# A change to a kernel

A Trainium2 kernel in raw Bass. Each change is traced through the code before it is run; then its result is given, and at the end why.

## The inputs

From the reference program:

~~~python
D_MODEL = 1024
BATCH = 1
SEQ = 512
DEPTH = 2
BRANCH_WIDTH = D_MODEL // 2
N_BRANCH = 3
POOL_WINDOWS = (2, 4, 8, 16)
POOL_GROUPS = len(POOL_WINDOWS)
POOL_WIDTH = BRANCH_WIDTH
POOL_GROUP_DIM = POOL_WIDTH // POOL_GROUPS
DA_HEAD_DIM = 64
DA_WIDTH = BRANCH_WIDTH
DA_HEADS = DA_WIDTH // (2 * DA_HEAD_DIM)
Q_BLOCK = 128
REL_BUCKETS = 32
REL_MAX_DIST = 128
RW_WIDTH = BRANCH_WIDTH
RW_HEAD_DIM = 64
RW_HEADS = RW_WIDTH // RW_HEAD_DIM
DECAY_RANK = 64
ICLR_RANK = 64
GATE_RANK = 128
RW_LOW = 2 * DECAY_RANK + 2 * ICLR_RANK + GATE_RANK
RW_SHIFT_WIDTH = 3 * RW_WIDTH + RW_LOW
RW_SPLITS = [RW_WIDTH, 2 * RW_WIDTH, 3 * RW_WIDTH,
             3 * RW_WIDTH + 2 * DECAY_RANK, 3 * RW_WIDTH + 2 * DECAY_RANK + 2 * ICLR_RANK]
GN_EPS = 64e-5
IN_SPLITS = [POOL_WIDTH, POOL_WIDTH + DA_WIDTH, POOL_WIDTH + 2 * DA_WIDTH,
             POOL_WIDTH + 3 * DA_WIDTH, POOL_WIDTH + 3 * DA_WIDTH + RW_SHIFT_WIDTH]
D_FF = 4 * D_MODEL
LN_EPS = 1e-5
CHUNK = 64
def setup_inputs(seed=0):
    out = dict(first_inputs(seed))
    for name, value in second_inputs(seed + 1).items():
        if name != "x":
            out[name + "_2"] = value
    return out
def setup_inputs(seed=0):
    import zlib
    import numpy as np
    out = dict(_drawn_inputs(seed))
    spreads = {}
    factors = {'ln0_b': 3.257,
     'pool_scale': 7.962,
     'da_lambda': 3.238,
     'da_subln_g': 8.0,
     'rw_w2': 8.0,
     'rw_a0': 8.0,
     'rw_a2': 2.734,
     'rw_k_k': 8.0,
     'rw_k_a': 8.0,
     'rw_r_k': 2.992,
     'rw_gn_g': 8.0,
     'rw_gn_b': 8.0,
     'b_gate': 8.0,
     'ln1_b': 3.347,
     'ln2_b': 3.345,
     'g_mix_2': 8.0,
     'b_in_2': 6.667,
     'qn_a_2': 8.0,
     'kn_a_2': 8.0,
     'qn_b_2': 8.0,
     'kn_b_2': 8.0,
     'rel_bias_2': 8.0,
     'g_ffn_2': 6.36}
    for name, (base, spread) in spreads.items():
        noise = np.random.default_rng([zlib.crc32(name.encode()), seed]).standard_normal(out[name].shape)
        drawn = base * np.exp(spread * noise) if base else spread * noise
        out[name] = jnp.asarray(drawn.astype(out[name].dtype))
    for name, factor in factors.items():
        out[name] = (out[name] * factor).astype(out[name].dtype)
    return out
~~~

## The kernel

This version passes the check below. Parts that the changes do not touch are left out, as marked.

~~~python
from contextlib import ExitStack
import math
import numpy as np
import concourse.bass as bass
from concourse import mybir
F32 = mybir.dt.float32
I32 = mybir.dt.int32
F32R = mybir.dt.float32r
ALU = mybir.AluOpType
ACT = mybir.ActivationFunctionType
AX = mybir.AxisListType
P = 128
S = 512
D = 1024
L = 2
TT = S // P
DT = D // P
RING = 2
UNIT = 4096
MODS = 6 * DT
MOD_SLOTS = 4
EARLY_GATES = 6
ALPHA = (2.0 * L) ** 0.25
LN_EPS = 1e-5
KAPPA = math.exp(-0.5)
GN_EPS = 64e-5
ROOT_GUESS = float(0x5f3759df)
POOL_WINDOWS = (2, 4, 8, 16)
PAD = 8
DH = 4
CH = 64
NC = S // CH
PAIRS = 4
GROUPS = 2 * PAIRS
AHEAD = 3
NSMALL = 1160
LEVELS = (2, 4, 8, 16, 32)
OFFSET = 12
AHEAD_BEATS = 7
UP_PIECE = 75
GU_PIECE = 56
HEAD = 4
ZT = 15
Z_ORDER = (4, 5, 6, 7, 12, 13, 14, 0, 1, 2, 3, 8, 9, 10, 11)
# ... lines 45 to 47 left out
TOPK = 128
TOP_STEPS = TOPK // 8 + 2
TOP_EARLY = 4
HQ = 8
NEG = -1.0e30
TAKEN = -3.0e38
EPS2 = 1e-6
INDEX_SCALE = (64 ** -0.5) * (8 ** -0.5)
UNITS1 = 35
UNITS2 = 31
X_LO = 27504
W_HI = X_LO + 4096
ARENA = W_HI + 4096 + 1000
UNITS = L * (UNITS1 + UNITS2)
def columns(spec):
    at, out = 0, {}
    for name, n in spec:
        out[name] = (at, at + n)
        at += n
    return out, at
CONST, NCONST = columns([
# ... lines 69 to 79 left out
def constants():
    c = np.zeros((P, NCONST), np.float32)
    def put(name, a):
        c[:a.shape[0], CONST[name][0]:CONST[name][0] + a.shape[1]] = a
# ... lines 84 to 95 left out
    put("level0", np.vstack([np.hstack([low(m) | one for m in LEVELS])] * 2))
    put("level1", np.vstack([np.hstack([low(m).T | one for m in LEVELS])] * 2))
    put("keep", np.ones((P, 1)) * (np.arange(S) % CH != 0))
    edges = []
    for side in (np.arange(PAD), np.arange(S - PAD, S)):
        for w in POOL_WINDOWS:
            hi, lo = np.minimum(side + w - w // 2, S), np.maximum(side - w // 2, 0)
            edges.append(1.0 / (hi - lo))
    put("edge", np.ones((P, 1)) * np.concatenate(edges)[None])
    theta = np.float32(500000.0) ** (-np.arange(0, 16, 2, dtype=np.float32) / np.float32(16))
    put("freq", np.ones((P, 1)) * theta[None].astype(np.float32))
    return c
def rel_buckets():
    rel = np.arange(-(S - 1), S)
    n = np.abs(rel)
    starts = [8, 12, 16, 23, 32, 46, 64, 91]
    large = 7 + sum((n >= s).astype(int) for s in starts)
    return np.where(rel > 0, 16, 0) + np.where(n < 8, n, np.minimum(large, 15))
def beats_of(g):
    j, d = g // 2, g % 2
    b0, b1 = ((0, 1), (2, 3))[d]
    turned = [("v_rows", j, (6,))] if d == 0 else []
    out = [[("prep", g, (b0, b1))], [], [("prep_w", g, ())], [], [("prep_a", g, ())], [], [("prep_b", g, ()), ("prep_ar", g, ())],
           [("gram", g, 0, (b0, b1))], [("gram", g, 1, (b0, b1)), ("unit", g, ())], [("turned", g, 0, (6,))] + turned,
           [("x0", g, (b0,)), ("turned", g, 1, (b1,))], [("turned", g, 2, (6,))]]
    for n in range(len(LEVELS)):
        last = n == len(LEVELS) - 1
        banks_a, banks_x, banks_t = (b0,), (b0,) if n else (6,), (b0,) if n == 0 or last else (6,)
        out += [[("inv_a", g, n, banks_a)] + ([("r0", g, (6,))] if last else []),
                ([] if last else [("inv_x", g, n, banks_x)]) + [("inv_t", g, n, banks_t)]]
    out += [[("wu", g, (b0, b1))], [("mq", g, (b0, b1))], [("oo", g, ())]]
    out += [[("link", g, i, (4 + i % 2,) if i < NC - 1 else ())] for i in range(NC)]
    if g == GROUPS - 1:
        out[-2].append(("ring_back", ()))
    if d:
        out[-1].append(("y_out", j, (7,)))
    return out
def steps_first(layer):
    out = []
    def add(name, *args, banks=()):
        out.append((name, args, banks))
    flip = 0
    add("pack_load")
    if layer == 0:
# ... lines 140 to 160 left out
    def project_one(name, i):
        nonlocal flip
        add(name, i, banks=((1, 5, 2, 6)[i] if i < HEAD else flip % 2,))
        flip += 1
    def project(name, n):
        for i in range(n):
            project_one(name, i)
# ... lines 168 to 268 left out
        last = tt == TT - 1
# ... lines 270 to 299 left out
        def of(*what):
            names = {"split": lambda n: ("split", (n,)), "qa": lambda n: ("qa_tile", (n,)), "out": lambda n: ("rows_out", ("qa", n))}
            return [names.get(name, lambda n: (name, (0, n)))(n) for name, n in what]
# ... lines 303 to 318 left out
def totals(steps, uses):
    times, banks = {}, [0] * 8
    for name, args in steps:
        times[name] = times.get(name, 0) + 1
    for which in uses.values():
        for b in which[0]:
            if b != "power":
                banks[b] += 1
    return times, banks, sum("power" in which[0] for which in uses.values())
def out_steps(add):
    add("out_open", 0, banks=(0, 1, 2, 3))
    for i in range(4):
        add("out", 0, i)
    add("out_open", 1, banks=(4, 5, 6, 7))
def down_steps(add, tiles):
    add("down_open", banks=tuple(range(8)))
    for m in range(tiles):
        if m == tiles // 2:
            add("next", 1)
        if m + AHEAD < tiles:
            add("hid_split", m + AHEAD)
        if m < (tiles - 1) // 4 * 4:
            add("down", m)
def tile_pieces(name, unit, n, args=()):
    return [((name, *args, i), unit + i // 4, DT, (0, DT), (i % 4 * P, i % 4 * P + P), ((name, *args, i), 0)) for i in range(n)]
def row_pieces(name, unit, args=(), width=512):
    return [((name, *args, i), unit, DT, (2 * i, 2 * i + 2), (0, width), None if i < 3 else ((name + "_open", *args), TT - 1))
            for i in range(4)]
def branch_pieces(n, unit):
    return [(("branch", n, 2 * j), unit, 4, (0, 4), (256 * j, 256 * j + 256), (("branch", n, 2 * j + 1), 0)) for j in range(4)]
def down_pieces(unit, tiles):
    last = (tiles - 1) // 4 * 4
    return [(("down", m) if m < last else ("down_last", 0), unit + m // 4, 4, (m % 4, m % 4 + 1), (0, D), None)
            for m in range(tiles)]
def first_pieces():
    out = tile_pieces("z", 0, ZT) + tile_pieces("u", 4, 4) + tile_pieces("q", 5, 4) + tile_pieces("k", 6, 4) + row_pieces("v", 7)
    for n in range(3):
        out += tile_pieces("gate", 8 + 3 * n, DT, (n,)) + branch_pieces(n, 10 + 3 * n)
    out += row_pieces("out", 17, (0,)) + tile_row_pieces(18)
    assert len(out) == UP_PIECE
    return out + tile_pieces("up", 19, FT1) + down_pieces(27, FT1)
def tile_row_pieces(unit):
    return [(("out_tile", 0), unit, DT, (2 * i, 2 * i + 2), (0, 512), (("out_open", 1), TT - 1)) for i in range(4)]
def with_splits(steps, pieces, floors, heads, placed=0):
    at = {(name,) + args: n for n, (name, args, _) in enumerate(steps)}
    first = [at[piece[0]] for piece in pieces]
    before, floor = {}, 0
    if ("split", placed - 1) not in at:
        steps = [("split", (p,), ()) for p in range(placed)] + steps
        at = {(name,) + args: n for n, (name, args, _) in enumerate(steps)}
# ... lines 369 to 374 left out
def number(steps):
    used, out, uses_of = {}, [], {}
    for name, args, banks in steps:
        uses = []
        for b in banks:
            uses.append(used.get(b, 0))
            used[b] = used.get(b, 0) + 1
        out.append((name, args))
        uses_of[(name,) + args] = (banks, uses)
    return out, uses_of
def steps_second():
    out = []
    def add(name, *args, banks=()):
        out.append((name, args, banks))
    def rows_of(name):
        add("rows_open", name, banks=(4, 5, 6, 7))
        for i in range(4):
            add("rows", name, i)
        for tt in range(TT):
            add("rows_out", name, tt)
# ... lines 395 to 404 left out
    def turns_of(name, n, banks=(2, 3)):
        for c in range(n):
            add("rows_T", name, c, banks=(banks[c % len(banks)],))
    rest = [(name, i, tt) for name in ("qb", "kb", "vb") for i in range(4) for tt in range(TT)]
    def more(n):
        for name, i, tt in rest[:n]:
            if (i, tt) == (0, 0):
                add("rows_open", name, banks=(4, 5, 6, 7))
            add(*(("rows", name, i) if tt == 0 else ("rows_more", name, i, tt)))
            if i == 3:
                add("rows_out", name, tt)
            if (i, tt) == (3, TT - 1):
                add("bias", name)
        del rest[:n]
# ... lines 419 to 527 left out
        last = tt == TT - 1
# ... lines 529 to 556 left out
def build(nc, stream, x_in, consts, pack1, ln_rows, edge1, pack2, edge2, pos, c_in, ada, out):
    ctx = ExitStack()
    def sbuf(name, cols, dt=F32, rows=P):
        return ctx.enter_context(nc.sbuf_tensor(name, [rows, cols], dt))
    def placed(name, cols):
        at = -(-nc.sbuf_base // 32) * 32
        return sbuf(name, cols), at
    def float32r_over(name, at, start, cols):
        return nc.alloc_sbuf_tensor_at(name, [P, cols], F32R, offset=at + 4 * start)
# ... lines 566 to 574 left out
    banks_all = ctx.enter_context(nc.psum_tensor("banks", [P, 8 * 512], F32))
    bank = [banks_all[:, 512 * b:512 * b + 512] for b in range(8)]
    def across(b):
        return banks_all[:, 512 * b + 256:512 * b + 768]
    def C(name, rows=P, first=0):
        a, b = CONST[name]
        return const[first:first + rows, a:b]
    def rows_tiles(t):
        return t[:, :].rearrange("p (k s) -> p k s", k=DT)
# ... lines 584 to 586 left out
    def tiny(n):
        small_at[0] += n
        assert small_at[0] <= NSMALL
        return small[:, small_at[0] - n:small_at[0]]
    def sem(name):
        return ctx.enter_context(nc.semaphore(name))
# ... lines 593 to 600 left out
    bank_full = [sem(f"bank{b}_full") for b in range(8)]
    bank_free = [sem(f"bank{b}_free") for b in range(8)]
# ... lines 603 to 609 left out
    def unit_of(ring_, n, k):
        s_ = n % RING
        return ring_[:, s_ * UNIT:(s_ + 1) * UNIT].rearrange("p (k c) -> p k c", k=k)
# ... lines 613 to 621 left out
    merged_lo = sem("merged_lo")
    def pair_product(out_, left, right, start, stop):
        first = nc.tensor.matmul(out_, left[1], right[0], start=start, stop=False)
        low = nc.tensor.matmul(out_, left[0], right[1], start=False, stop=False)
        return first, low, nc.tensor.matmul(out_, left[0], right[0], start=False, stop=stop)
# ... lines 627 to 631 left out
        def __init__(self, eng, before):
            self.eng, self.before = eng, before
        def wait_ge(self, s_, value):
            value += self.before.get(s_.name, 0)
            if value > 0:
                self.eng.wait_ge(s_, value)
        def drain(self):
            return self.eng.drain()
        def dma_start(self, *args, **kw):
            return self.eng.dma_start(*args, **kw)
    class Feed:
        def __init__(self, base, pieces, hid_, tiles, pairs, heads):
            self.base, self.pieces, self.hid, self.tiles, self.pairs = base, pieces, hid_, tiles, pairs
            self.heads = {first + i: (memory, i) for first, memory in heads.items() for i in range(HEAD)}
            self.at = {}
            for p, piece in enumerate(pieces):
                self.at.setdefault(piece[0], p)
            self.down = len(pieces) - tiles
            self.counted = {}
            for p, piece in enumerate(pieces):
                if piece[5] is None:
                    self.counted[p] = len(self.counted) + 1
        def unit(self, p):
            return self.pieces[p][1]
        def raw(self, p, memory=ring):
            _, unit, k, (r0, r1), (c0, c1), _ = self.pieces[p]
            return unit_of(memory, self.base + unit, k)[:, r0:r1, c0:c1]
        def wait_loaded(self, eng, unit):
            eng.wait_ge(slot_loaded[(self.base + unit) % RING], 16 * ((self.base + unit) // RING + 1))
        def hi(self, p):
            _, _, _, (r0, r1), (c0, c1), _ = self.pieces[p]
            memory, at_ = self.heads.get(p, (hi_ring, p % 4))
            a = memory[:, at_ * 1024:at_ * 1024 + (r1 - r0) * (c1 - c0)]
            return a.rearrange("p (k c) -> p k c", k=r1 - r0)
        def held_before(self, p):
            if p in self.heads:
                return None
            p -= 4
            p -= 4 if p in self.heads else 0
            return p if p >= 0 else None
        def weights(self, p):
            return self.hi(p), self.raw(p, ring_r)
        def hid_pair(self, m):
            a = self.pairs[:, (m % 4) * 1024:(m % 4 + 1) * 1024]
            return a[:, 0:512], a[:, 512:1024]
        def wait_used(self, eng, uses, p):
            if self.pieces[p][5] is None:
                eng.wait_ge(piece_used, self.counted[p])
            else:
                step, i = self.pieces[p][5]
                eng.wait_ge(bank_full[uses[step][0][i]], uses[step][1][i] + 1)
    def feed_scalar(act, feed, name, n, uses, hid_done):
        if name == "split":
            if n == 0 or feed.unit(n) != feed.unit(n - 1):
                feed.wait_loaded(act, feed.unit(n))
            if n >= 4 and feed.held_before(n) is not None:
                feed.wait_used(act, uses, feed.held_before(n))
            nc.scalar.activation(feed.hi(n), feed.raw(n), ACT.Copy).then_inc(split_hi, 1)
        else:
            if n >= 4:
                feed.wait_used(act, uses, feed.down + n - 4)
            hid_done(n)
            nc.scalar.activation(feed.hid_pair(n)[0], feed.hid[:, n, :], ACT.Copy).then_inc(hid_hi, 1)
    def feed_gpsimd(pool, feed, n):
        pool.wait_ge(split_hi, n + 1)
        nc.gpsimd.tensor_tensor(feed.raw(n, ring_r), feed.raw(n), feed.hi(n).bitcast(F32), ALU.subtract).then_inc(split_lo, 1)
    def feed_vector(dve, feed, n):
        dve.wait_ge(hid_hi, n + 1)
        hi, lo = feed.hid_pair(n)
        nc.vector.tensor_tensor(lo, feed.hid[:, n, :], hi.bitcast(F32), ALU.subtract).then_inc(hid_lo, 1)
    def feed_product(pe, feed, p, out_, begin, right, col=0, part=None, tokens=slice(0, S)):
        if not part:
            pe.wait_ge(split_lo, p + 1)
        release = begin(feed.unit(p))
        w = feed.weights(p)
        k = w[0].shape[1]
        for t in range(k) if part is None else range(2 * part, 2 * part + 2):
            first, _, last = pair_product(out_, [a[:, t, col:col + P] for a in w], [a[:, t, tokens] for a in right],
                                       t == 0, t == k - 1)
            if release and t == 0:
                first.then_inc(weights_used, 1)
        return last
    def feed_rows(pe, feed, p, i, banks, left, begin):
# ... lines 715 to 717 left out
        for tt in range(TT):
# ... lines 719 to 725 left out
            if i == 3:
                last.then_inc(bank_full[banks[tt]], 1)
        if i < 3:
            last.then_inc(piece_used, 1)
    def feed_row_tile(pe, feed, p, tt, left, begin, turned=()):
        for i in range(4):
            if i % 2 == 0:
# ... lines 733 to 738 left out
            for t in range(2):
                first, _, last = pair_product(bank[4 + tt][:, :], [a[:, 2 * i + t, tt * P:(tt + 1) * P] for a in left],
                                              [a[:, t, :] for a in w], i == 0 and t == 0, i == 3 and t == 1)
                if release and t == 0:
                    first.then_inc(weights_used, 1)
        last.then_inc(bank_full[4 + tt], 1)
    def feed_row_part(pe, feed, p, i, tt, b, left, begin):
        if tt == 0:
# ... lines 747 to 754 left out
        if i == 3:
            last.then_inc(bank_full[b], 1)
        elif tt == TT - 1:
            last.then_inc(piece_used, 1)
    def feed_down(pe, feed, name, n, uses, begin):
        last_unit = (feed.tiles - 1) // 4 * 4
        if name == "down_open":
            return
        if name == "down":
# ... lines 764 to 767 left out
            for half in range(2):
                for tt in range(TT):
# ... lines 770 to 773 left out
                    if release:
                        first.then_inc(weights_used, 1)
                        release = False
            last.then_inc(piece_used, 1)
            return
        for half in ((1,) if name == "down_rest" else (0,) if n == TT - 1 else (0, 1)):
            for m in range(last_unit, feed.tiles):
# ... lines 781 to 787 left out
                if release:
                    first.then_inc(weights_used, 1)
            last.then_inc(bank_full[n + 4 * half], 1)
        if n == TT - 1 and half == 1:
            low.then_inc(weights_used, 1)
    def chain(eng, step):
        n = 0
        def link(ins):
            nonlocal n
            ins.then_inc(step, 1)
            n += 1
            eng.wait_ge(step, n)
        return link
    def drained(eng, uses, *step, only=None):
        for i, (b, n) in enumerate(zip(*uses[step])):
            if b != "power" and only in (None, i):
                eng.wait_ge(bank_free[b], n + 1)
    def meet(eng, k):
        if k:
            eng.drain().then_inc(engines_done, 1)
            eng.wait_ge(engines_done, 4 * k)
    def region(start, tiles, cols=S):
        return arena[:, start:start + tiles * cols].rearrange("p (t c) -> p t c", t=tiles)
    pack = arena[:, 0:NPACK1]
    def K(name, i=0, n=None):
        a, b = PACK1[name]
        return pack[:, a + i:(b if n is None else a + i + n)]
# ... lines 815 to 817 left out
    def chunks(a, n):
        return a.rearrange("p (c a t) -> p c a t", c=NC, a=n)
    ARI = [arena[:, free + 1536 * n:free + 1536 * n + 1536].rearrange("p (a t) -> p a t", a=3) for n in range(3)]
    V = [arena[:, a_:a_ + 512].rearrange("p (q e k) -> p q e k", q=4, e=2) for a_ in (16744, 17256)]
    BB = [arena[:, a_:a_ + 1024].rearrange("p (a t) -> p a t", a=2) for a_ in (17768, 18792)]
    X, XT, T1 = [[arena[:, a_ + 512 * d:a_ + 512 * d + 512].rearrange("p (b t) -> p b t", b=8) for d in range(2)]
                 for a_ in (19816, 20840, 21864)]
    GM = [ring[:, 3072 * d:3072 * d + 3072].rearrange("p (q e b a t) -> p q e b a t", q=4, e=2, b=2, a=3) for d in range(2)]
    WU = [ring[:, 6144 + 1024 * d:7168 + 1024 * d].rearrange("p (q e a t) -> p q e a t", q=4, e=2, a=2) for d in range(2)]
    AR0 = [arena[:, a_:a_ + 1024].rearrange("p (q e a t) -> p q e a t", q=4, e=2, a=2) for a_ in (22888, W_HI)]
    QM = [chunks(arena[:, a_:a_ + 1024], 2) for a_ in (W_HI + 1024, W_HI + 2048)]
# ... lines 829 to 889 left out
    exp_done = sem("exp_done")
    prob_ready = sem("prob_ready")
    o_scaled = sem("o_scaled")
    merged_ready = sem("merged_ready")
    x_ready = sem("x_ready")
    roots_ready = sem("roots_ready")
    hid_ready = sem("hid_ready")
    lam_exp = sem("lam_exp")
    lam_sum = sem("lam_sum")
    HALVES = [(a, b) for a in range(2) for b in range(2)]
    def halves(g):
        return 17 * (g // 2) + 9 * (g % 2)
    def side(i):
        return slice(64 * i, 64 * i + 64)
    def wide(name, level):
        return name == "inv_t" and level in (0, len(LEVELS) - 1) or name in ("inv_a", "inv_x") and level > 0
    def first_tensor(pe, k_, layer, uses):
        feed = feed1[layer]
        seen = {}
        def mm(out_, lhsT, rhs, start, stop):
            return nc.tensor.matmul(out_, lhsT, rhs, start=start, stop=stop)
        def take(b, n):
            pe.wait_ge(bank_free[b], n)
        def begin(n):
            if n in seen:
                return False
            seen[n] = True
            feed.wait_loaded(pe, n)
            return n > 0 and n not in (3, 4)
        def step(name, *args):
            banks, use = uses[(name,) + tuple(args)]
            if name == "opened":
                meet(pe, k_)
            if name == "z_half":
# ... lines 924 to 927 left out
                elif args[0] == 0:
                    for turned in (0, 4):
                        pe.wait_ge(bank_free[turned], 2 - TT)
                feed_product(pe, feed, feed.at["z", args[0]], bank[b][:, 0:S // 2], begin, x_pair, tokens=slice(0, S // 2))
            elif name in ("z", "u", "q", "k"):
# ... lines 933 to 964 left out
                    ins = nc.tensor.transpose(bank[b][0:8, tt * P:(tt + 1) * P], power[:, tt * 8:tt * 8 + 8], C("ident"))
                ins.then_inc(bank_full[b], 1)
            elif name == "kk_scale":
                j, b = args[0], banks[0]
                take(b, use[0])
                drained(pe, uses, "kk_turn")
                mm(bank[b][:, :], C("expand", 8)[:, j * P:(j + 1) * P], temp[0:8, 4, :], True, True).then_inc(bank_full[b], 1)
            elif name == "v_rows":
                j, b = args[0], banks[0]
# ... lines 974 to 976 left out
                    ins = nc.tensor.transpose(bank[b][:, q * P:(q + 1) * P], z[:, 8 + j, q * P:(q + 1) * P], C("ident"))
                ins.then_inc(bank_full[b], 1)
            elif name == "prep":
# ... lines 980 to 983 left out
                for which, b, n in ((0, banks[0], use[0]), (1, banks[1], use[1])):
                    take(b, n)
                    h = slice(64 * d, 64 * d + 64)
                    w = K(("w2", "a2")[which])[h, j * P:(j + 1) * P]
                    mm(bank[b][:, :], w, z[h, 12 + which, :], True, True).then_inc(bank_full[b], 1)
            elif name == "gram":
                g, n = args
                A, B = ARI[g % 3], BB[g % 2]
                if n == 0:
                    pe.wait_ge(prep_ab, g + 1)
                for b, m in zip(banks, use):
                    take(b, m)
                for i in range(2):
                    for part in range(2):
                        for p_, e in HALVES:
                            c = 4 * n + 2 * i + p_
                            ins = mm(bank[banks[e]][side(p_), (2 * i + part) * P:(2 * i + part + 1) * P],
                                     B[side(e), part, c * CH:(c + 1) * CH], A[side(e), 0:2, c * CH:(c + 1) * CH],
                                     True, True)
                            if (i, part, p_) == (1, 1, 1):
                                ins.then_inc(bank_full[banks[e]], 1)
            elif name == "turned":
                g, which = args
                b = banks[0]
                take(b, use[0])
                for q in range(4):
                    src = ARI[g % 3][:, 0, q * P:(q + 1) * P] if which == 0 else BB[g % 2][:, which - 1, q * P:(q + 1) * P]
                    ins = nc.tensor.transpose(bank[b][:, q * P:(q + 1) * P], src, C("ident"))
                ins.then_inc(bank_full[b], 1)
            elif name in ("x0", "r0", "inv_a", "inv_x", "inv_t"):
                g, d = args[0], args[0] % 2
                for b, m in zip(banks, use):
                    take(b, m)
                if name == "x0":
                    pe.wait_ge(first_done, g + 1)
                elif name == "r0":
                    drained(pe, uses, "gram", g, 1)
                    drained(pe, uses, "v_rows", g // 2)
                elif name != "inv_a":
                    drained(pe, uses, "inv_a", g, args[1])
                    if args[1]:
                        drained(pe, uses, "inv_t", g, args[1] - 1)
                elif args[1]:
                    drained(pe, uses, "inv_x", g, args[1] - 1)
                else:
                    drained(pe, uses, "x0", g)
                level = args[1] if len(args) > 1 else 0
                for q in range(4):
                    for e in range(2):
                        for p_ in range(2):
                            n, straight, crossed = 2 * q + e, side(p_), side(p_ ^ e)
                            h = crossed if level and name in ("inv_x", "inv_t") else straight
                            to = crossed if name == "inv_a" and level or name == "inv_t" and level < len(LEVELS) - 1 else straight
                            left, right = {"x0": (XT[d][h, n, :], C("ident2")[h]), "r0": (GM[d][h, q, e, 1, 0, :], V[g // 2 % 2][h, q, e, :]),
                                           "inv_a": (GM[d][h, q, e, 0, 0, :], X[d][h, n, :]), "inv_x": (XT[d][h, n, :], T1[d][h, n, :]),
                                           "inv_t": (T1[d][h, n, :], XT[d][h, n, :])}[name]
                            at = (4 * e + q if wide(name, level) else n) * CH
                            to = across(banks[0])[to, at:at + CH] if wide(name, level) else bank[banks[0]][to, at:at + CH]
                            ins = mm(to, left, right, True, True)
                ins.then_inc(bank_full[banks[0]], 1)
            elif name == "wu":
                g, d = args[0], args[0] % 2
                for b, m in zip(banks, use):
                    take(b, m)
                drained(pe, uses, "turned", g, 0)
                drained(pe, uses, "r0", g)
                drained(pe, uses, "inv_t", g, len(LEVELS) - 1)
                for q in range(4):
                    for e in range(2):
                        for p_ in range(2):
                            h = side(p_)
                            ins = mm(bank[banks[q // 2]][h, (q % 2 * 2 + e) * P:(q % 2 * 2 + e + 1) * P], XT[d][h, 2 * q + e, :],
                                     AR0[d][h, q, e, :, :].rearrange("p a t -> p (a t)"), True, True)
                    if q % 2:
                        ins.then_inc(bank_full[banks[q // 2]], 1)
            elif name == "mq":
                g, d = args[0], args[0] % 2
                for b, m in zip(banks, use):
                    take(b, m)
                drained(pe, uses, "wu", g)
                drained(pe, uses, "turned", g, 1)
                for q in range(4):
                    for e, p_ in HALVES:
                        ins = mm(bank[banks[p_]][side(e), q * P:(q + 1) * P], WU[d][side(p_), q, e, 0, :],
                                 GM[d][side(p_), q, e, 0, 1:3, :].rearrange("p a t -> p (a t)"), True, True)
                        if (q, e) == (3, 1):
                            ins.then_inc(bank_full[banks[p_]], 1)
            elif name == "oo":
                g, d, j = args[0], args[0] % 2, args[0] // 2
                (y_bank,), (y_use,) = uses[("y_out", j)]
                if d == 0:
                    take(y_bank, y_use)
                drained(pe, uses, "turned", g, 2)
                drained(pe, uses, "wu", g)
                for p_ in range(2):
                    h = side(p_)
                    pe.wait_ge(halves_done, halves(g) + p_)
                    for q in range(4):
                        c = 2 * q + p_
# ... lines 1083 to 1121 left out
            elif name == "gn_mean":
                j, b = args[0], banks[0]
                take(b, use[0])
                drained(pe, uses, "y_out", j)
                mm(bank[b][:, :], C("ones_head"), yc[:, j, :], True, True).then_inc(bank_full[b], 1)
            elif name == "gn_out":
                j = args[0]
# ... lines 1129 to 1133 left out
                pe.wait_ge(yc_bonus, j + 1)
                mm(bank[banks[1]][:, :], C("ones_head"), temp[:, 5, :], True, True).then_inc(bank_full[banks[1]], 1)
                take(banks[2], use[2])
                pe.wait_ge(low_ready, 1)
                mm(bank[banks[2]][:, :], K("g2", j * P, P), z[:, 14, :], True, True).then_inc(bank_full[banks[2]], 1)
            elif name == "pool_mix":
                g, b = args[0], banks[0]
                take(b, use[0])
                pe.wait_ge(mixed_ready, g + 1)
                mm(bank[b][:, :], K("pool_w", g * P, P), u_pad[:, g, PAD:PAD + S], True, True).then_inc(bank_full[b], 1)
            elif name == "att_qk":
                n = args[0]
# ... lines 1146 to 1160 left out
                    ins = nc.tensor.transpose(bank[banks[0]][:, kt * P:(kt + 1) * P], prob[n % 4][:, 0, kt * P:(kt + 1) * P], C("ident"))
# ... lines 1162 to 1178 left out
                    ins = nc.tensor.transpose(bank[b][:, qt * P:(qt + 1) * P], o_tok[:, qt, h * P:(h + 1) * P], C("ident"))
# ... lines 1180 to 1211 left out
                        ins = nc.tensor.transpose(bank[b][:, k * P:(k + 1) * P], x_tok[:, tt, (4 * i + k) * P:(4 * i + k + 1) * P], C("ident"))
# ... lines 1213 to 1230 left out
    def last_read(act):
        act.wait_ge(bank_full[2 * TT - 1], 0)
    def normed(layer, which, tt):
        return ((which + 1) % 3 if layer == 0 else which) * TT + tt + 1
    def turn_scalar(act, tt, banks, use):
        for i in range(2):
            act.wait_ge(bank_full[banks[i]], use[i] + 1)
            nc.scalar.activation(x_pair[0][:, 4 * i:4 * i + 4, tt * P:(tt + 1) * P],
                                 bank[banks[i]][:, :].rearrange("p (k s) -> p k s", k=4), ACT.Copy).then_inc(turned_hi, 1)
    def turn_vector(dve, tt, banks, turned):
        here = slice(tt * P, (tt + 1) * P)
        for i in range(2):
            dve.wait_ge(turned_hi, turned + i + 1)
            nc.vector.tensor_tensor(x_pair[1][:, 4 * i:4 * i + 4, here], bank[banks[i]][:, :].rearrange("p (k s) -> p k s", k=4),
                                    x_pair[0][:, 4 * i:4 * i + 4, here].bitcast(F32), ALU.subtract).then_inc(bank_free[banks[i]], 1)
    def first_scalar(act, k_, layer, uses, link):
        feed = feed1[layer]
        def filled(b, n):
            act.wait_ge(bank_full[b], n + 1)
        def f(out_, in_, func, **kw):
            return nc.scalar.activation(out_, in_, func, **kw)
        def step(name, *args):
# ... lines 1253 to 1305 left out
                    f(temp[:, i, :], bank[banks[i]][:, :], ACT.Tanh, scale=0.5,
                      bias=half_w0[:, col:col + 1]).then_inc(bank_free[banks[i]], 1)
            elif name == "prep_a":
                g = args[0]
                d = g % 2
                act.wait_ge(prep_sum, g + 1)
                total = temp[:, 2, :].rearrange("p (c t) -> p c t", c=NC)[:, :, CH - 1 if d == 0 else 0]
                f(decay_end[g % 4], total, ACT.Exp, scale=-KAPPA)
                f(temp[:, 4, :], temp[:, 2, :], ACT.Exp, scale=-KAPPA)
                link(f(temp[:, 3, :], temp[:, 3, :], ACT.Exp, scale=-KAPPA))
                f(temp[:, 2, :], temp[:, 2, :], ACT.Exp, scale=KAPPA).then_inc(prep_exp, 1)
            elif name == "turned":
                g, which = args
                d = g % 2
                filled(b, n)
                out_ = AR0[d][:, :, :, 0, :] if which == 0 else GM[d][:, :, :, which - 1, 2, :]
                f(out_, bank[b][:, :].rearrange("p (q e k) -> p q e k", q=4, e=2), ACT.Copy).then_inc(bank_free[b], 1)
            elif name in ("inv_x", "inv_t") and wide(name, args[1]):
                filled(b, n)
                f((XT if name == "inv_t" else X)[args[0] % 2].rearrange("p (q e) t -> p e q t", e=2),
                  across(b).rearrange("p (e q t) -> p e q t", e=2, q=4), ACT.Copy).then_inc(bank_free[b], 1)
            elif name in ("x0", "inv_x", "inv_t"):
                filled(b, n)
                f((XT if name == "inv_t" else X)[args[0] % 2], bank[b][:, :].rearrange("p (b t) -> p b t", b=8), ACT.Copy)\
                    .then_inc(bank_free[b], 1)
            elif name == "r0":
                filled(b, n)
                f(AR0[args[0] % 2][:, :, :, 1, :], bank[b][:, :].rearrange("p (q e k) -> p q e k", q=4, e=2), ACT.Copy)\
                    .then_inc(bank_free[b], 1)
            elif name == "wu":
                for i in range(2):
                    filled(banks[i], use[i])
                    f(WU[args[0] % 2][:, 2 * i:2 * i + 2, :, :, :].rearrange("p q e a t -> p (q e a t)"), bank[banks[i]][:, :], ACT.Copy)\
                        .then_inc(bank_free[banks[i]], 1)
            elif name == "link" and banks:
                g, i = args
                d, c = g % 2, (i, NC - 1 - i)[g % 2]
                filled(b, n)
                f(state[:, d, (i + 1) % 2, :], bank[b][:, 0:CH], ACT.Copy, scale=decay_end[g % 4][:, c:c + 1]).then_inc(bank_free[b], 1)
            elif name == "y_out":
                filled(b, n)
                f(yc[:, args[0], :], bank[b][:, :], ACT.Copy).then_inc(bank_free[b], 1)
            elif name == "gn":
                for j in range(PAIRS):
                    drained(act, uses, "gn_mean", j)
                    f(temp[:, j, :], yc[:, j, :], ACT.Square).then_inc(yc_squared, 1)
            elif name == "u":
                i = args[0]
# ... lines 1354 to 1438 left out
    def load_late(act):
        b = CONST["ident"][1]
        act.dma_start(pack, pack1[0:P, :]).then_inc(pack_loaded, 16)
        act.dma_start(const[:, b:], consts[:, b:]).then_inc(const_loaded, 16)
    def load_chunk(act, layer, j):
        at_ = (layer * MODS + j) * P
        act.dma_start(mod_slot[j % MOD_SLOTS], ada[at_:at_ + P, :]).then_inc(mod_loaded[j % MOD_SLOTS], 16)
# ... lines 1446 to 1470 left out
    def first_vector(dve, k_, layer, uses, link):
        feed = feed1[layer]
        V = nc.vector
        def filled(b, n):
            dve.wait_ge(bank_full[b], n + 1)
        def again(b, n):
            dve.wait_ge(bank_free[b], n + 1)
        def cols(ap, n, k):
            return ap.rearrange("p (c t) -> p c t", c=n)
        def step(name, *args):
# ... lines 1481 to 1534 left out
                    link(V.tensor_copy(cols(ARI[n][:, 2, :], NC, CH), C("ident2").unsqueeze(1).to_broadcast([P, NC, CH])))
# ... lines 1536 to 1577 left out
            elif name == "prep_ar":
# ... lines 1579 to 1582 left out
                A = ARI[g % 3]
# ... lines 1584 to 1594 left out
            elif name == "unit":
# ... lines 1596 to 1600 left out
                link(V.tensor_tensor(low_t, low_t, C("ident2").unsqueeze(1).to_broadcast([P, 8, CH]), ALU.add))
                V.tensor_tensor(XT[d], low_t, up.unsqueeze(1).to_broadcast([P, 8, CH]), ALU.mult).then_inc(first_done, 1)
            elif name == "inv_a":
                g, lev = args
# ... lines 1605 to 1612 left out
            elif name == "mq":
                g, d = args[0], args[0] % 2
                for p_ in range(2):
                    dve.wait_ge(bank_full[banks[p_]], use[p_] + 1)
                    V.tensor_tensor(QM[d].rearrange("p (q two) a t -> p q two a t", two=2)[:, :, p_, :, :],
                                    bank[banks[p_]][:, :].rearrange("p (q a t) -> p q a t", q=4, a=2),
                                    ARI[g % 3][:, 1:3, :].rearrange("p a (q two t) -> p q two a t", q=4, two=2)[:, :, p_, :, :], ALU.add).then_inc(bank_free[banks[p_]], 1)
            elif name == "gn_mean":
                j = args[0]
# ... lines 1622 to 1659 left out
            elif name == "pool_mix":
# ... lines 1661 to 1665 left out
                A, B, U = pool_tmp[:, 0, :], pool_tmp[:, 1, :], u_pad[:, g, :]
# ... lines 1667 to 1673 left out
                F = (A, B, A, B)[g]
# ... lines 1675 to 1788 left out
    def K2(name, i=0, n=None):
        a, b = PACK2[name]
        return pack_b[:, a + i:(b if n is None else a + i + n)]
# ... lines 1792 to 1818 left out
    def gate2_at(k, dt):
        return gates2_early[dt] if k == 0 and dt < EARLY_GATES else gates2[:, dt, :]
    def rel2_at(h):
        return rel2[:, (h + HQ // 2) % HQ, :]
# ... lines 1823 to 1867 left out
    LATE = ("qb", "kb", "vb")
    staged_order = ["qa", "qi", "misc", "qb", "kb"]
    HEADS_LATE = ("qb", "kb")
    def stage_use(uses, name):
        return [("rows_open", name)]
    ROWS = {"qa": (0, 512), "qi": (512, 512), "misc": (2560, 200), "qb": (1024, 512), "kb": (1536, 512), "vb": (2048, 512)}
    TWO_PI = (6.28125, 0.0019350051879882812, 2 * math.pi - 6.28125 - 0.0019350051879882812)
    ROUND = 12582912.0
    def setup_scalar(act):
        act.wait_ge(angles_ready, 1)
        nc.scalar.activation(rope_cs, angle, ACT.Sin)
    def setup_vector(dve, link):
        V = nc.vector
# ... lines 1881 to 1893 left out
    def second_tensor(pe, k_, layer, uses):
        feed = feed2[layer]
        seen = {}
        def mm(out_, lhsT, rhs, start, stop):
            return nc.tensor.matmul(out_, lhsT, rhs, start=start, stop=stop)
        def take(b, n):
            pe.wait_ge(bank_free[b], n)
        def begin(n):
            if n in seen:
                return False
            seen[n] = True
            feed.wait_loaded(pe, n)
            return n > 0
        def step(name, *args):
# ... lines 1908 to 1915 left out
                    ins = nc.tensor.transpose(bank[b][:, c * P:(c + 1) * P], gt_wide[:, c, :], C("ident"))
# ... lines 1917 to 1924 left out
                        ins = nc.tensor.transpose(bank[banks[i]][:, k * P:(k + 1) * P], src, C("ident"))
# ... lines 1926 to 1948 left out
                    ins = nc.tensor.transpose(bank[b][:, tt * P:(tt + 1) * P], src, C("ident"))
# ... lines 1950 to 1959 left out
            elif name == "s_qk":
# ... lines 1961 to 1968 left out
                queries = (q2T, k2T)[a][hh, h // 2, qt * P:(qt + 1) * P]
                mm(bank[b][:, 0:(qt + 1) * P], queries, keys, True, True).then_inc(bank_full[b], 1)
            elif name == "s_tr":
                a, i = args
# ... lines 1973 to 1976 left out
                    ins = nc.tensor.transpose(bank[b][:, kt * P:(kt + 1) * P], prob2[a][:, i % 4, kt * P:(kt + 1) * P], C("ident"))
# ... lines 1978 to 1997 left out
                    ins = nc.tensor.transpose(bank[b][:, c * P:(c + 1) * P], y_rows[:, qt % 2, c * P:(c + 1) * P], C("ident"))
# ... lines 1999 to 2043 left out
    def second_scalar(act, k_, layer, uses, link):
        feed = feed2[layer]
        def f(out_, in_, func, **kw):
            return nc.scalar.activation(out_, in_, func, **kw)
        def step(name, *args):
# ... lines 2049 to 2052 left out
            def filled(b_=None, n_=None):
                act.wait_ge(bank_full[b if b_ is None else b_], (n if b_ is None else n_) + 1)
# ... lines 2055 to 2145 left out
            elif name == "s_turn":
# ... lines 2147 to 2150 left out
                if a == 0:
                    f(y2_value[:, :, here], turned, ACT.Copy).then_inc(bank_free[b], 1)
                else:
                    f(y2_hi[1][:, :, here], turned, ACT.Copy).then_inc(branch_hi, 1)
                if a == 0 and qt == TT - 1:
                    act.dma_start(arena[:, 13104:15152], edge2[layer * P:(layer + 1) * P, HQ // 2 * S:HQ * S]).then_inc(rel_loaded_2, 16)
# ... lines 2157 to 2213 left out
    def second_vector(dve, k_, layer, uses, link):
        feed = feed2[layer]
        V = nc.vector
        def power_of(proj):
            return power_kb if proj == "kb" else power
        def again(b_, n_):
            dve.wait_ge(bank_free[b_], n_ + 1)
# ... lines 2221 to 2225 left out
            def filled(b_=None, n_=None):
                dve.wait_ge(bank_full[b if b_ is None else b_], (n if b_ is None else n_) + 1)
# ... lines 2228 to 2483 left out
    phases, before = [], {}
    for k in range(2 * L):
        first, layer = k < L, k % L
        steps, uses = steps_first(layer) if first else steps_second()
# ... lines 2488 to 2490 left out
    def perform(eng, first_program, second_program, *extra):
        programs = [(first_program if first else second_program)(Side(eng, begun), k, layer, uses, *extra)
                    for k, (first, layer, _, _, uses, begun) in enumerate(phases)]
        for k, phase in enumerate(phases):
            for name, args in phase[3]:
                if name != "next":
                    programs[k](name, *args)
                elif k + 1 < len(phases):
                    for early, its_args in phases[k + 1][2][args[0]]:
                        programs[k + 1](early, *its_args)
    block = ctx.enter_context(nc.Block())
    @block.sync
    def _(sp):
        for tt in range(TT):
            sp.dma_start(x_tok[:, tt, :], x_in[tt * P:(tt + 1) * P, :]).then_inc(x_loaded[tt], 16)
        with sp.Fori(0, UNITS // RING) as r:
            for s_ in range(RING):
                sp.wait_ge(weights_used, r * RING + (s_ + 1))
                sp.dma_start(ring[:, s_ * UNIT:(s_ + 1) * UNIT],
                             stream[bass.ds(r * (RING * P) + s_ * P, P), :]).then_inc(slot_loaded[s_], 16)
    @block.tensor
    def _(pe):
        pe.sem_inc(weights_used, RING)
        perform(pe, first_tensor, second_tensor)
    @block.scalar
    def _(act):
        a, b = CONST["ident"]
        act.dma_start(const[:, a:b], consts[:, a:b]).then_inc(ident_loaded, 16)
        act.dma_start(rows, ln_rows[2 * L * P:(2 * L + 1) * P, :]).then_inc(rows_loaded, 16)
        act.dma_start(pos_i[:, :], pos).then_inc(aux_loaded, 16)
        perform(act, first_scalar, second_scalar, chain(act, act_step))
        act.wait_ge(out_stored, 16 * TT)
    @block.gpsimd
    def _(pool):
        nc.gpsimd.memset(half_minus, -0.5).then_inc(setup_done, 1)
        pool.wait_ge(setup_done, 1)
        perform(pool, first_gpsimd, second_gpsimd)
    @block.vector
    def _(dve):
        perform(dve, first_vector, second_vector, chain(dve, dve_step))
    ctx.close()
def unit_rows(w, width):
    k = w.shape[0] // P
    u = np.zeros((P, UNIT // width, width), np.float32)
    u[:, :k, :w.shape[1]] = w.reshape(k, P, w.shape[1]).transpose(1, 0, 2)
    return u.reshape(P, UNIT)
def columns_of(v):
    return v.reshape(-1, P).T
# ... lines 2539 to 2553 left out
def first_pack(i, l):
    lam_init = 0.8 - 0.6 * math.exp(-0.3 * l)
    rep = lambda a: np.broadcast_to(a.reshape(1, -1), (P, a.size))
    parts = [i["rw_w2"][l].reshape(P, 512), i["rw_a2"][l].reshape(P, 512), i["rw_g2"][l], rep(i["da_lambda"][l]), np.full((P, 1), lam_init, np.float32),
             np.full((P, 1), 1.0 - lam_init, np.float32)]
    for name in ("pool_scale", "b_gate", "rw_mu_prev", "rw_mu_next", "rw_w0", "rw_a0", "rw_k_k", "rw_k_a", "rw_r_k",
                 "rw_gn_g", "rw_gn_b", "da_subln_g"):
        parts.append(columns_of(i[name][l].reshape(-1)))
    parts.append(i["pool_w"][l].transpose(1, 0, 2).reshape(P, 512))
    return np.concatenate(parts, axis=1).astype(np.float32, copy=False)
# ... lines 2564 to 2581 left out
def second_pack(i, l):
    rep = lambda a: np.broadcast_to(a.reshape(1, -1), (P, a.size))
    b, ada = i["b_in_2"][l], i["b_ada_2"][l]
    parts = [rep(b[0:512]), rep(b[640:1152]), rep(b[1224:2760]), rep(np.concatenate([b[512:640], b[1152:1224]]))]
    parts += [rep(i[n][l]) for n in ("qn_a_2", "kn_a_2")]
    parts += [columns_of(np.tile(i[n][l], 2)) for n in ("qn_b_2", "kn_b_2")]
    parts += [columns_of(ada), columns_of(i["g_mix_2"][l]), columns_of(i["g_ffn_2"][l]), columns_of(b[2760:])]
    return np.concatenate(parts, axis=1)
def second_biases(i, l):
    apart = np.arange(P)[:, None] - np.arange(S)[None, :] + S - P
    return i["rel_bias_2"][l][:, np.clip(apart, -63, 256) + 63].transpose(1, 0, 2).reshape(P, HQ * S)
def kernel(**inputs):
# ... lines 2594 to 2623 left out
    for name, a in arrays.items():
        a = arrays[name] = np.ascontiguousarray(a)
        t[name] = nc.dram_tensor(name, a.shape, mybir.dt.from_np(a.dtype), kind="ExternalInput").ap()
    t["out"] = nc.dram_tensor("out", (S, D), F32, kind="ExternalOutput").ap()
# ... lines 2628 to 2632 left out
~~~

## The check

Each version is built for the chip and then run in the instruction-level simulator with its race detector on. The run must end, and the outputs must be finite and agree with the reference within bounds. A version can fail by a data race, a semaphore race, a deadlock, NaN or inf, wrong values, a read of memory that it has not written, or a refusal by the build. The simulator fills memory that was never written with NaN and refuses most reads of bytes that still belong to an earlier tile.

## Change 1, to the kernel above

~~~diff
--- before.py
+++ after.py
@@ -116,12 +116,12 @@
     b0, b1 = ((0, 1), (2, 3))[d]
     turned = [("v_rows", j, (6,))] if d == 0 else []
     out = [[("prep", g, (b0, b1))], [], [("prep_w", g, ())], [], [("prep_a", g, ())], [], [("prep_b", g, ()), ("prep_ar", g, ())],
-           [("gram", g, 0, (b0, b1))], [("gram", g, 1, (b0, b1)), ("unit", g, ())], [("turned", g, 0, (6,))] + turned,
-           [("x0", g, (b0,)), ("turned", g, 1, (b1,))], [("turned", g, 2, (6,))]]
+           [("gram", g, 0, (b0, b1))], [("gram", g, 1, (b0, b1)), ("unit", g, ())], [("turned", g, 0, (b0,))] + turned,
+           [("x0", g, (b0,)), ("turned", g, 1, (b1,))], [("turned", g, 2, (6,)), ("r0", g, (b0,))]]
     for n in range(len(LEVELS)):
         last = n == len(LEVELS) - 1
-        banks_a, banks_x, banks_t = (b0,), (b0,) if n else (6,), (b0,) if n == 0 or last else (6,)
-        out += [[("inv_a", g, n, banks_a)] + ([("r0", g, (6,))] if last else []),
+        banks_a, banks_x, banks_t = (b0,), (b0,) if n else (6,), (6,) if n else (b0,)
+        out += [[("inv_a", g, n, banks_a)],
                 ([] if last else [("inv_x", g, n, banks_x)]) + [("inv_t", g, n, banks_t)]]
     out += [[("wu", g, (b0, b1))], [("mq", g, (b0, b1))], [("oo", g, ())]]
     out += [[("link", g, i, (4 + i % 2,) if i < NC - 1 else ())] for i in range(NC)]
@@ -902,7 +902,7 @@
     def side(i):
         return slice(64 * i, 64 * i + 64)
     def wide(name, level):
-        return name == "inv_t" and level in (0, len(LEVELS) - 1) or name in ("inv_a", "inv_x") and level > 0
+        return name == "inv_t" and level == 0 or name in ("inv_a", "inv_x") and level > 0 or name == "r0"
     def first_tensor(pe, k_, layer, uses):
         feed = feed1[layer]
         seen = {}
@@ -1006,9 +1006,18 @@
                 g, which = args
                 b = banks[0]
                 take(b, use[0])
-                for q in range(4):
-                    src = ARI[g % 3][:, 0, q * P:(q + 1) * P] if which == 0 else BB[g % 2][:, which - 1, q * P:(q + 1) * P]
-                    ins = nc.tensor.transpose(bank[b][:, q * P:(q + 1) * P], src, C("ident"))
+                if which == 0:
+                    drained(pe, uses, "gram", g, 1)
+                    for q in range(4):
+                        for e in range(2):
+                            for p_ in range(2):
+                                at = (4 * e + q) * CH
+                                ins = mm(across(b)[side(p_ ^ e), at:at + CH], ARI[g % 3][side(e), 0, (2 * q + p_) * CH:(2 * q + p_ + 1) * CH],
+                                         C("ident2")[side(e)], True, True)
+                else:
+                    drained(pe, uses, "turned", g, 0)
+                    for q in range(4):
+                        ins = nc.tensor.transpose(bank[b][:, q * P:(q + 1) * P], BB[g % 2][:, which - 1, q * P:(q + 1) * P], C("ident"))
                 ins.then_inc(bank_full[b], 1)
             elif name in ("x0", "r0", "inv_a", "inv_x", "inv_t"):
                 g, d = args[0], args[0] % 2
@@ -1033,7 +1042,7 @@
                         for p_ in range(2):
                             n, straight, crossed = 2 * q + e, side(p_), side(p_ ^ e)
                             h = crossed if level and name in ("inv_x", "inv_t") else straight
-                            to = crossed if name == "inv_a" and level or name == "inv_t" and level < len(LEVELS) - 1 else straight
+                            to = crossed if name == "inv_a" and level or name in ("inv_t", "r0") else straight
                             left, right = {"x0": (XT[d][h, n, :], C("ident2")[h]), "r0": (GM[d][h, q, e, 1, 0, :], V[g // 2 % 2][h, q, e, :]),
                                            "inv_a": (GM[d][h, q, e, 0, 0, :], X[d][h, n, :]), "inv_x": (XT[d][h, n, :], T1[d][h, n, :]),
                                            "inv_t": (T1[d][h, n, :], XT[d][h, n, :])}[name]
@@ -1051,11 +1060,11 @@
                 for q in range(4):
                     for e in range(2):
                         for p_ in range(2):
-                            h = side(p_)
-                            ins = mm(bank[banks[q // 2]][h, (q % 2 * 2 + e) * P:(q % 2 * 2 + e + 1) * P], XT[d][h, 2 * q + e, :],
+                            h = side(p_ ^ e)
+                            ins = mm(bank[banks[e]][side(p_), q * P:(q + 1) * P], XT[d][h, 2 * q + e, :],
                                      AR0[d][h, q, e, :, :].rearrange("p a t -> p (a t)"), True, True)
-                    if q % 2:
-                        ins.then_inc(bank_full[banks[q // 2]], 1)
+                        if q == 3:
+                            ins.then_inc(bank_full[banks[e]], 1)
             elif name == "mq":
                 g, d = args[0], args[0] % 2
                 for b, m in zip(banks, use):
@@ -1318,8 +1327,12 @@
                 g, which = args
                 d = g % 2
                 filled(b, n)
-                out_ = AR0[d][:, :, :, 0, :] if which == 0 else GM[d][:, :, :, which - 1, 2, :]
-                f(out_, bank[b][:, :].rearrange("p (q e k) -> p q e k", q=4, e=2), ACT.Copy).then_inc(bank_free[b], 1)
+                if which == 0:
+                    f(AR0[d][:, :, :, 0, :].rearrange("p q e k -> p e q k"), across(b).rearrange("p (e q k) -> p e q k", e=2, q=4), ACT.Copy)\
+                        .then_inc(bank_free[b], 1)
+                else:
+                    f(GM[d][:, :, :, which - 1, 2, :], bank[b][:, :].rearrange("p (q e k) -> p q e k", q=4, e=2), ACT.Copy)\
+                        .then_inc(bank_free[b], 1)
             elif name in ("inv_x", "inv_t") and wide(name, args[1]):
                 filled(b, n)
                 f((XT if name == "inv_t" else X)[args[0] % 2].rearrange("p (q e) t -> p e q t", e=2),
@@ -1330,12 +1343,12 @@
                     .then_inc(bank_free[b], 1)
             elif name == "r0":
                 filled(b, n)
-                f(AR0[args[0] % 2][:, :, :, 1, :], bank[b][:, :].rearrange("p (q e k) -> p q e k", q=4, e=2), ACT.Copy)\
+                f(AR0[args[0] % 2][:, :, :, 1, :].rearrange("p q e k -> p e q k"), across(b).rearrange("p (e q k) -> p e q k", e=2, q=4), ACT.Copy)\
                     .then_inc(bank_free[b], 1)
             elif name == "wu":
                 for i in range(2):
                     filled(banks[i], use[i])
-                    f(WU[args[0] % 2][:, 2 * i:2 * i + 2, :, :, :].rearrange("p q e a t -> p (q e a t)"), bank[banks[i]][:, :], ACT.Copy)\
+                    f(WU[args[0] % 2][:, :, i, :, :].rearrange("p q a t -> p q (a t)"), bank[banks[i]][:, :].rearrange("p (q c) -> p q c", q=4), ACT.Copy)\
                         .then_inc(bank_free[banks[i]], 1)
             elif name == "link" and banks:
                 g, i = args
~~~

### Trace

1. Diff hunks.
- `beats_of`: `turned g 0` moves from bank 6 to b0. `r0` moves from beside the last `inv_a` on bank 6 to just behind `turned g 2`, on b0. `inv_t` uses bank 6 at every level except 0.
- `wide`: `r0` becomes wide, and the last `inv_t` stops being wide.
- Tensor `turned`: which 0 becomes 16 matmuls into `across(b)` behind a gram drain. The other two get a drain of `turned g 0`.
- Tensor `to`: the last `inv_t` and `r0` go to crossed halves.
- Tensor `wu`: crossed operands, outputs by `banks[e]`.
- Scalar: the copies of `turned 0`, `r0` and `wu` are rearranged. Buffers are AR0 and WU.

2. Beats of one group, numbered from 0: 7 and 8 gram, 9 `turned 0` (+ `v_rows`), 10 `x0` and `turned 1`, 11 `turned 2` and `r0`, 12+2n `inv_a`, 13+2n `inv_x`/`inv_t`, 22 `wu`, 23 `mq`, 24 `oo`. For d=0, b0=0 and b1=1; for d=1 they are 2 and 3. `across(b)` covers columns 512b+256 to 512b+768, so at b=0 it is columns 256..767: the second half of bank 0 and the first half of bank 1. With `at = (4*e+q)*CH`, e=0 gives 0..255 (bank b0) and e=1 gives 256..511 (bank b1). A wide step therefore writes b1 while its banks entry names only b0.

3. Are the layouts consistent? `turned 0` multiplies `ARI[side(e), 0, chunk 2q+p_]` transposed by `ident2[side(e)]`, giving time rows and channel columns of half e, placed at side(p_^e). `r0` reads GM and V straight and writes crossed. The last `inv_t` reads T1 and XT at crossed and writes crossed. `wu` reads XT and AR0 at `side(p_ ^ e)` and writes `side(p_)` of `banks[e]`, columns q*128. The Scalar copy fills `WU[:, :, i]` from bank i by q, so block (q, e) lands in its old place, straight, as `mq` reads it. The values agree.

4. `wu` signalling: at q=3 the increment is attached to the p_=1 matmul or to both? The line `if q == 3` stands inside `for e`, after the p_ loop, so `banks[0]` gets one increment at e=0 and `banks[1]` one at e=1. Each bank's matmuls for all q precede it on the tensor queue. The count stays one per bank use.

5. `turned 0` wide writes b1 while the list counts only b0. Prior b1 user: gram 1. `drained(pe, uses, "gram", g, 1)` waits on both gram banks, so this closes. Afterwards `turned 1` overwrites b1. Its `take(b1)` counts only gram 1, but the added `drained(pe, uses, "turned", g, 0)` waits for the Scalar read of the wide area. `x0` on b0 takes behind `turned 0`. Closed too.

6. Now `r0` wide at b0, beat 11. For e=1 it writes the first half of b1. Last b1 user: `turned g 1`, whose transposes fill all 512 columns of b1 and whose reader is Scalar:
`f(GM[d][:, :, :, which - 1, 2, :], bank[b][:, :]...).then_inc(bank_free[b], 1)`.
What does `r0` wait for on the tensor side?
- `take(b0, m)`: the preceding b0 use is `x0`, freed by the Scalar copy of `x0`.
- `drained(pe, uses, "gram", g, 1)`: older uses.
- `drained(pe, uses, "v_rows", g // 2)`: beat 9 of the even group, older.
None names `bank_free[b1]` at the count of `turned 1`.

7. Does an indirect path supply it? Scalar runs steps in list order: copy of `x0`, then copy of `turned 1`, then copy of `turned 2`. Waiting on `x0` proves nothing about the later `turned 1` copy. Between `turned 1` and `r0` on the tensor queue stands `turned 2`: it waits `take(6, ...)` and the drain of `turned 0`. For d=0 (g=0) the preceding bank 6 use is `v_rows` at beat 9. For d=1 it would be the previous group's `inv_t` level 4 at beat 21, which with OFFSET 12 lines up with this group's beat 9. Both come before `turned 1`. Nothing waits for the `turned 2` copy, which would have implied the `turned 1` copy.

8. How is the first wide step of the earlier layout ordered against the same read? That was `inv_t` level 0 at beat 13. In front of it `inv_x` level 0 takes bank 6, whose previous use was `turned 2`; its free count needs the Scalar copy of `turned 2`, later in Scalar's FIFO than the copy of `turned 1`. The order passed through bank 6. The new `r0` stands before `inv_x` 0 and has no such link.

9. Can neighbouring groups' steps supply it? By the offset, g-1 is at `wu` (22) and `mq` (23), and g+1 has not begun `prep`. `mq(g-1)` waits for the drain of `wu(g-1)`, which is a Scalar copy. If g-1 goes first in a beat, `wu(g-1)` precedes `turned 1` on Scalar; if it goes second, `mq(g-1)` follows `r0` on the tensor queue. Neither helps. For g=0 no earlier group exists. The lines that interleave beats with other work are left out, so an incidental wait cannot be excluded, but no printed line supplies one for all eight groups.

10. Consequence: 16 `r0` matmuls, half of them into b1 columns 0..255, may start once the `x0` copy is done, while Scalar is copying the 512 columns of b1. The PSUM page of the Trainium skill says that a TensorE write and a ScalarE read on one bank and quadrant at once collide, and that guarding must be by bank. Here even the bytes overlap.

11. Remaining places. `inv_a` 0 takes b0 behind `r0`. `inv_t` 0 wide still follows `inv_x` 0's bank 6 take. The last `inv_t`, narrow on bank 6, takes behind `inv_t` 3. `wu` takes b0 behind `inv_a` 4, and drains `inv_t` 4, `r0` and `turned 0`. The wide users of b1 at levels 1 to 4 all precede these through b0. The new operands are fp32 matmul inputs in SBUF and ScalarE reads of PSUM, both legal; the ScalarE copy across two banks has the form that `inv_x` uses.

12. Weighing: layouts, counts and waits close except one. `r0` overwrites half of b1 with nothing ordering it behind the Scalar read of `turned 1`, in each group. The waits form no cycle, so a hang is not indicated. The forecast is a data race on PSUM bank b1, with a small doubt for the unprinted interleaving.

Verdict before the run: it fails with a data race (chance of passing: 10 in 100).

### Result

The version failed with a data race.

~~~text
PsumBankConflict: PSUM bank conflict (core 0): PE WRITE(banks) and the earlier Activation READ(banks) both use PSUM bank 1, partitions 64-95, and nothing orders them: the earlier instruction is Activation instruction #75 and engine PE is only synchronized with Activation instructions through #74.
Prior Instruction I-26185 : ACT Activation wait:S[bank1_full]>=9 out=[dt.float32@ring_set+128:[[8192, 128], [384, 8], [1, 64]]] in=[dt.float32@banks_set+512:[[4096, 128], [1, 512]], 0, 1, 0] func=ActivationFunctionType.Copy  update:S[bank1_free]++1
Current Instruction I-794 :  PE Matmult out=[dt.float32@banks_set+262656:[[4096, 64], [1, 64]]] in=[dt.float32@arena_set+16808:[[36696, 64], [1, 64]], dt.float32@ring_set+576:[[8192, 64], [1, 64]]] start_tensor_calc=True stop_tensor_calc=True tile_size=(64, 64) tile_position=(0, 64) 
~~~

## Trying a fix

Steps 6, 7 and 10 found this fault. `bank1_full>=9` and `ring_set+128` mark `turned` 1 reading bank 1; `banks_set+262656` (64*4096+512), `arena_set+16808` and `ring_set+576` mark `r0`, q=0, e=1. `r0` needs that read's release; step 8's order through bank 6 comes too late.

~~~diff
--- before.py
+++ after.py
@@ -1028,4 +1028,5 @@
                 elif name == "r0":
                     drained(pe, uses, "gram", g, 1)
+                    drained(pe, uses, "turned", g, 1)
                     drained(pe, uses, "v_rows", g // 2)
                 elif name != "inv_a":
~~~

The added wait names b1 at the count that the copy of `turned` 1 brings, so both halves of the wide `r0` follow their readers. Scalar makes that copy before its `r0` step and needs nothing from `r0`, so no cycle arises and no count changes. Later wide steps on b1 follow the `r0` copy through `inv_a` 0. The remaining doubt is the left-out interleaving and a second fault in the rearranged layouts or the last `inv_t` on bank 6. Chance of passing: 88 in 100.

The patched version passed the check.

The pass confirms that the missing order was the one on b1; the patched version was not run on a chip. The patch cures the fault and keeps the whole change. The wait stands before all 16 `r0` matmuls, so the e=0 blocks, which write only b0, wait for the `turned` 1 copy too. The forecast's doubt about left-out interleaving did not come true.

## Why change 1 failed

What decides the case is that `take` and `drained` wait only on the banks that a step lists, while a wide step also writes b1. In the passing kernel `r0` was narrow on bank 6. The PSUM page of the Trainium skill says that a TensorE write meeting a ScalarE read in one bank and quadrant errors and corrupts data, so a chip is exposed whenever they overlap (not run).

The trace in hindsight. The forecast was right. Steps 6 and 7 decided it. Step 9 rested on the left-out interleaving; the result settles that doubt for the reported group, and the patched version passed with the missing wait added for all groups. Step 10's collision on the chip remains not run.

To carry over. When a PSUM step becomes wide across two banks, or a wide step moves earlier, check that its waits, direct or through other steps, also order it after the last use of the second bank by another engine, since a count for the first bank alone need not cover it.
